# A change to a kernel

A Trainium2 kernel in Tile for eight cores. Each change is traced through the code before it is run; then its result is given, and at the end why.

## The inputs

From the reference program:

~~~python
D_MODEL = 1024
BATCH = 1
SEQ = 512
DEPTH = 1
RWKV_HEAD_DIM = 64
RWKV_HEADS = D_MODEL // (2 * RWKV_HEAD_DIM)
RWKV_WIDTH = RWKV_HEADS * RWKV_HEAD_DIM
DECAY_LORA = 64
ICLR_LORA = 64
GATE_LORA = 128
GN_EPS = 64e-5
N_DIR = 2
DA_HEAD_DIM = 64
DA_HEADS = D_MODEL // (4 * DA_HEAD_DIM)
DA_V_DIM = 2 * DA_HEAD_DIM
DA_QK_WIDTH = DA_HEADS * 2 * DA_HEAD_DIM
DA_V_WIDTH = DA_HEADS * DA_V_DIM
SUBLN_EPS = 1e-5
Q_BLOCK = 128
ROPE_THETA = 500000.0
ROPE_DIM = DA_HEAD_DIM // 4
D_FF = 4 * D_MODEL
PLE_DIM = 256
N_BRANCH = 2
RMS_EPS = 1e-6
RWKV_COLS = 3 * RWKV_WIDTH + N_DIR * DECAY_LORA + N_DIR * ICLR_LORA + GATE_LORA
DA_COLS = 2 * DA_QK_WIDTH + DA_V_WIDTH
GATE_COLS = N_BRANCH * D_MODEL
IN_COLS = RWKV_COLS + DA_COLS + GATE_COLS
kernel_name = "hybrid_rwkv7_diffattn_gated_encoder"
~~~

The reference program's inputs, by name, type and shape, before any split over the cores:

~~~text
x: bfloat16 [1, 512, 1024]
p: bfloat16 [1, 1, 512, 256]
norm_mix: bfloat16 [1, 1024]
w_in: bfloat16 [1, 1024, 5504]
shift_mu_prev: bfloat16 [1, 1920]
shift_mu_next: bfloat16 [1, 1920]
rwkv_w0: bfloat16 [1, 2, 512]
rwkv_w2: bfloat16 [1, 2, 64, 512]
rwkv_a0: bfloat16 [1, 2, 512]
rwkv_a2: bfloat16 [1, 2, 64, 512]
rwkv_g2: bfloat16 [1, 128, 512]
rwkv_k_k: bfloat16 [1, 512]
rwkv_k_a: bfloat16 [1, 512]
rwkv_r_k: bfloat16 [1, 8, 64]
rwkv_ln_w: bfloat16 [1, 512]
rwkv_ln_b: bfloat16 [1, 512]
rwkv_w_o: bfloat16 [1, 512, 1024]
da_lq1: bfloat16 [1, 64]
da_lk1: bfloat16 [1, 64]
da_lq2: bfloat16 [1, 64]
da_lk2: bfloat16 [1, 64]
da_subln_w: bfloat16 [1, 128]
da_w_o: bfloat16 [1, 512, 1024]
w_out: bfloat16 [1, 1024, 1024]
norm_ffn: bfloat16 [1, 1024]
w_ff1: bfloat16 [1, 1024, 4096]
w_ff2: bfloat16 [1, 4096, 1024]
norm_ple: bfloat16 [1, 1024]
w_ple_gate: bfloat16 [1, 1024, 1024]
w_ple_proj: bfloat16 [1, 256, 1024]
norm_final: bfloat16 [1024]
~~~

## The kernel

This version passes the check below. Parts that the changes do not touch are left out, as marked.

~~~python
import math
import numpy as np
import ml_dtypes
from concourse import mybir
import concourse.bass as bass
ALU = mybir.AluOpType
AF = mybir.ActivationFunctionType
BF = mybir.dt.bfloat16
F32 = mybir.dt.float32
ALL = ("core_a", "core_b", "hbm")
G8 = [list(range(8))]
def input_shard_spec():
    return {
        "x": (None, ALL, None),
        "p": (None, None, ALL, None),
        "rwkv_w0": (None, None, ALL),
        "rwkv_w2": (None, None, None, ALL),
        "rwkv_a0": (None, None, ALL),
        "rwkv_a2": (None, None, None, ALL),
        "rwkv_g2": (None, None, ALL),
        "rwkv_k_k": (None, ALL),
        "rwkv_k_a": (None, ALL),
# ... lines 23 to 28 left out
def _consts():
# ... lines 30 to 34 left out
    S, T = s[:, None], t[None, :]
    D = d[:, None]
# ... lines 37 to 40 left out
    for l in (1, 2, 4, 8, 16, 32):
        same = (S // (2 * l)) == (T // (2 * l))
        lo = same & ((S // l) % 2 == 1) & ((T // l) % 2 == 0)
        hi = same & ((S // l) % 2 == 0) & ((T // l) % 2 == 1)
        lv.append(np.where(D == 0, lo, hi))
        lvt.append(np.where(D == 0, hi, lo))
    ml = np.concatenate(lv, axis=1).astype(np.float32)
    mlt1 = lvt[0].astype(np.float32)
    eye2 = (S == T).astype(np.float32)
    blk = (d[:, None] == d[None, :]).astype(np.float32)
    rot = np.zeros((128, 128), np.float32)
    for o in (0, 64):
        for i in range(8):
            rot[o + i, o + i + 8] = -1.0
            rot[o + i + 8, o + i] = 1.0
    pos = np.arange(512, dtype=np.float32)
    inv = 500000.0 ** (-np.arange(0, 16, 2, dtype=np.float32) / 16)
    ang = pos[None, :] * inv[:, None]
    cosT = np.ones((128, 512), np.float32)
    sinT = np.zeros((128, 512), np.float32)
    for o in (0, 64):
        sc = 0.125 if o == 0 else 1.0
        cosT[o:o + 64] *= sc
        for h in (0, 8):
            cosT[o + h:o + h + 8] = np.cos(ang) * sc
            sinT[o + h:o + h + 8] = np.sin(ang) * sc
    one = np.ones((128, 128), np.float32)
    pieces = dict(ident=ident, m4=m4, ml=ml, mlt1=mlt1, eye2=eye2, blk=blk, rotT=rot.T, cosT=cosT, sinT=sinT, one=one)
    offs, cur, arrs = {}, 0, []
    for k, a in pieces.items():
        offs[k] = (cur, a.shape[1])
        cur += a.shape[1]
        arrs.append(a)
    big = np.concatenate(arrs, axis=1).astype(b16)
    scanm = np.ones((128, 512), np.float32)
    scanm[:64, 0::64] = 0.0
    scanm[64:, 63::64] = 0.0
    return big, offs, scanm.astype(b16)
def kernel(tc, ins, outs):
    nc = tc.nc
    PE, V, A, P, SP = nc.tensor, nc.vector, nc.scalar, nc.gpsimd, nc.sync
    ds = bass.ds
    pid = nc.partition_id()
    big, offs, scanm_np = _consts()
    big_d = nc.inline_tensor(big)
    scanm_d = nc.inline_tensor(scanm_np)
    CE = math.exp(-0.5)
    with tc.sbuf_pool(name="sb", bufs=1) as sb, tc.psum_pool(name="ps", bufs=1) as pp:
        GROUPS = {
            "s0": ("loA", "hA"), "s1": ("hT", "f2_0"), "s2": ("w_gtb", "w_ff"), "s6": ("w_rw", "w_pg"), "s7": ("w_out", "fin"),
            "b0": ("thw", "lnv", "x1"), "b1": ("lw", "x2"), "b2": ("I_", "x3"), "b4": ("junk", "oo"),
            "d0": ("twd", "dq", "x1g"), "d1": ("tha", "n1_sq"), "d2": ("na", "x2g"), "d3": ("kf", "n2_sq"), "d4": ("sqk", "rv", "sq3"),
            "d5": ("dgk", "x3g"), "d6": ("kT", "mg"), "d7": ("warm", "mb"), "d8": ("prk",), "d10": ("e3", "yo"),
            "d11": ("sgd",), "f0": ("AM", "f1"), "f1": ("PTs", "fR0"), "t1": ("t1", "lno"), "t2": ("t2", "oR"),
            "zu": ("xn", "ZU"), "g0": ("ZR", "f2_1"), "g1": ("ZV", "f2_2"),
        }
        TAGS = {n: g for g, ns in GROUPS.items() for n in ns}
        ROT = {"Xr": 4, "Tmr": 4, "Umr": 4, "pe": 4, "u": 2, "dm": 4}
        def T(name, shape, dt=BF, rot=None):
            if rot:
                return sb.tile(shape, dt, name=name, tag=rot, bufs=ROT[rot])
            return sb.tile(shape, dt, name=name, tag=TAGS.get(name, name))
        def PS(tag, shape=(128, 512), dt=F32):
            return pp.tile(list(shape), dt, name="ps_" + tag, tag=tag, bufs={"r": 5, "o": 3}[tag])
        def nosync(after, before):
            tc.add_manual_dep(after.ins, before.ins.name,
                              mybir.DependencyInfo(mybir.DependencyClass.NoSync, mybir.DependencyReason.DATA), reason="order")
        tanhs = []
        def ld(dst, src, eng=SP):
            return eng.dma_start(out=dst, in_=src)
        def after(later, first):
            tc.add_manual_dep(later.ins, first.ins.name,
                              mybir.DependencyInfo(mybir.DependencyClass.Sync, mybir.DependencyReason.DATA), reason="queue")
            return later
        ET = mybir.EngineType
        with tc.manual_schedule(engines={ET.PE, ET.DVE, ET.Activation, ET.SP}):
            warm = T("warm", [128, 512])
            V.memset(warm[:], 0.0)
            psw = PS("o")
            for i in range(9):
                PE.matmul(psw[:], warm[:, 0:128], warm[:], start=True, stop=True)
            cst = T("cst", [128, big.shape[1]])
            pa = T("pa", [15, 128])
            pa2 = T("pa2", [24, 128])
            pb = T("pb", [15, 64])
            w_rw = T("w_rw", [128, 8, 832])
            w_lora, w_k, w_rv = w_rw[:, :, 0:384], w_rw[:, :, 384:448], w_rw[:, :, 448:576]
            w_qk, w_dv = w_rw[:, :, 576:704], w_rw[:, :, 704:832]
            wv = ins["w_in"][0].rearrange("(k p) f -> p k f", p=128)
            mup, mun = ins["shift_mu_prev"], ins["shift_mu_next"]
            x_own = T("x_own", [64, 1024])
            w2b = T("w2b", [128, 128])
            a2b = T("a2b", [128, 128])
            w2s = T("w2s", [128, 64])
            a2s = T("a2s", [128, 64])
            g2 = T("g2", [128, 64])
            ld(x_own[:], ins["x"][0])
            ld(cst[:, 0:128], big_d[:, 0:128], A)
            ld(pa[0:8, :], ins["norm_mix"][0].rearrange("(a b) -> a b", b=128), A)
            ld(pb[0:3, :], mup[0, 0:1536].rearrange("(a b) -> a b", b=512)[:, ds(pid * 64, 64)])
# ... lines 141 to 154 left out
            C = {k: cst[:, o:o + n] for k, (o, n) in offs.items()}
# ... lines 156 to 161 left out
            V.memset(a2b[:], 0.0)
            ones = T("ones", [128, 128])
            V.memset(ones[:], 1.0)
            ones32 = T("ones32", [64, 128], F32)
            V.memset(ones32[:], 1.0)
# ... lines 167 to 181 left out
            def pad(name, M=128):
                u = T(name, [128, 514], rot="u")
                V.memset(u[0:M, 0:1], 0.0)
                V.memset(u[0:M, 513:514], 0.0)
                return u
# ... lines 187 to 190 left out
            A.activation(junk[:], x_own[:], AF.Square, accum_out=ss[:])
            V.tensor_scalar(ss[:], ss[:], 1.0 / 1024, 1e-6, op0=ALU.mult, op1=ALU.add)
            P.tensor_tensor(rs[:], ss[:], nhalf[0:64, 0:1], op=ALU.pow)
            ps = PS("o", (128, 8), BF)
# ... lines 195 to 200 left out
            V.memset(epsc[:, 2:3], 1e-5)
            xn = T("xn", [64, 1024])
            V.tensor_scalar(xn[:], x_own[:], rs[:], None, op0=ALU.mult)
            ps = PS("r", (128, 512), BF)
            for k in range(8):
                PE.transpose(ps[:, k * 64:(k + 1) * 64], xn[:, k * 128:(k + 1) * 128], ident[0:64, 0:64])
            hO = T("hO", [128, 8, 64])
            V.tensor_tensor(hO[:], ps[:].rearrange("p (k f) -> p k f", k=8),
# ... lines 209 to 211 left out
            lo = T("lo", [128, 192])
            with tc.collective(replica_groups=G8, shared_outs=[hT[:], loA[:]], sems=2) as cc:
                r0, r1 = cc.sems
                i0 = cc.remote_dma_broadcast_einops(hT[:], hO[:].rearrange("p k f -> p (k f)"), remote_sem=r0, repeat="R p f -> S p R f")
                ps = PS("r", (128, 192))
                for j in range(3):
# ... lines 218 to 220 left out
                lo_ev = A.copy(lo[:], ps[:])
                i1 = cc.remote_dma_broadcast_einops(loA[:], lo[:], remote_sem=r1, repeat="R p f -> S p R f")
                cc.wait_inc(r0, i0, acquire=[hT[:]])
                cc.wait_inc(r1, i1, acquire=[loA[:]])
            hTv = hT[:].rearrange("p r (k t) -> p r k t", k=8)
            loV = loA[:].rearrange("p r (j t) -> p r j t", j=3)
# ... lines 227 to 231 left out
            ld(cst[:, 128:], big_d[:, 128:])
            ld(g2[:], ins["rwkv_g2"][0])
            w_gtb = T("w_gtb", [128, 8, 1024])
            w_gta = T("w_gta", [128, 8, 1024])
            def wload(name, cols, k=8, src=None):
                t = T(name, [128, k, cols])
                ld(t[:], src)
                return t
# ... lines 240 to 251 left out
            w_pp = wload("w_pp", 1024, 2, src=ins["w_ple_proj"][0].rearrange("(k p) f -> p k f", p=128))
            w_do = wload("w_do", 1024, 4, src=ins["da_w_o"][0].rearrange("(k p) f -> p k f", p=128))
            w_ro = wload("w_ro", 1024, 4, src=ins["rwkv_w_o"][0].rearrange("(k p) f -> p k f", p=128))
            w_out = T("w_out", [128, 8, 1024])
# ... lines 256 to 266 left out
            for k in range(8):
                PE.transpose(ps[:, k * 64:k * 64 + 64], x_own[:, k * 128:k * 128 + 128], ident[0:64, 0:64])
            psw = PS("o")
            for i in range(5):
                PE.matmul(psw[:], warm[:, 0:128], warm[:], start=True, stop=True)
            xT = T("xT", [128, 512])
            A.copy(xT[:], ps[:])
            MUP = {"wd": 8, "ad": 9, "gd": 10, "r": 40, "k": 41, "v": 42}
            MUN = {"wd": 11, "ad": 12, "gd": 13, "r": 43, "k": 44, "v": 45}
            KK, KA, LNW, LNB, RK, SUB, GF, GP, GO = 50, 51, 52, 53, 54, 14, 0, 8, 16
            c0 = T("c0", [128, 12], F32)
            V.tensor_tensor(c0[:, 0:3], pc[:, 8:11], pc[:, 11:14], op=ALU.add)
            V.tensor_tensor(c0[:, 3:6], pc[:, 40:43], pc[:, 43:46], op=ALU.add)
            V.tensor_scalar(c0[:, 0:6], c0[:, 0:6], -1.0, 1.0, op0=ALU.mult, op1=ALU.add)
            C0 = {"wd": 0, "ad": 1, "gd": 2, "r": 3, "k": 4, "v": 5}
            hp = T("hp", [128, 8], F32)
# ... lines 283 to 285 left out
            V.tensor_scalar(hp[:, 2:3], pc[:, KA:KA + 1], 0.5, None, op0=ALU.mult)
            V.tensor_scalar(hp[:, 3:4], pc[:, KA:KA + 1], -0.5, 1.0, op0=ALU.mult, op1=ALU.add)
            V.tensor_tensor(hp[:, 5:6], pc[:, KK:KK + 1], pc[:, KK:KK + 1], op=ALU.mult)
            V.tensor_scalar(hp[:, 4:5], pc[:, SUB:SUB + 1], 0.8, None, op0=ALU.mult)
            def cols(nm, sl):
                return (c0[sl, C0[nm]:C0[nm] + 1], pc[sl, MUP[nm]:MUP[nm] + 1], pc[sl, MUN[nm]:MUN[nm] + 1])
            def diag3(nm, base=None):
                out = []
                for j, col in enumerate(cols(nm, slice(0, 128))):
                    t = T(f"dg_{nm}{j}", [128, 128])
                    V.tensor_scalar(t[:], (ident if base is None else base[:]), col, None, op0=ALU.mult)
                    out.append(t[:])
                return out
            def diag_dup(nm):
                out = []
                for j, col in enumerate(cols(nm, slice(0, 64))):
                    t = T(f"dg_{nm}{j}", [64, 128])
                    V.tensor_scalar(t[:].rearrange("p (a b) -> p a b", a=2),
                                    ident[0:64, 0:64].unsqueeze(1).to_broadcast([64, 2, 64]), col, None, op0=ALU.mult)
                    out.append(t[:])
                return out
            dg = {"wd": diag3("wd"), "k": diag_dup("k")}
            for d in range(2):
                o = slice(d * 64, d * 64 + 64)
                V.tensor_copy(a2b[o, o], a2s[o, :])
                V.tensor_copy(w2b[o, o], w2s[o, :])
            dg["ad"] = diag3("ad", a2b)
            dg["r"] = diag_dup("r")
            dg["v"] = []
            for j, col in enumerate(cols("v", slice(64, 128))):
                t = T(f"dg_v{j}", [128, 64])
                V.tensor_scalar(t[64:128, :], ident[64:128, 64:128], col, None, op0=ALU.mult)
                dg["v"].append(t[64:128, :])
            dg["gd"] = diag3("gd")
            rkw = T("rkw", [128, 64])
            V.tensor_scalar(rkw[:], ones[:, 0:64], pc[:, RK:RK + 1], None, op0=ALU.mult)
            cen = T("cen", [64, 64])
            V.tensor_tensor(cen[:], ident[0:64, 0:64], m64[:], op=ALU.subtract)
            def proj_mm(ps, w, ks, M=128):
                for k in ks:
                    PE.matmul(ps[0:M, :].rearrange("p (r t) -> p r t", r=8), w[:, k, :], hTv[:, :, k, :],
                              start=(k == 0), stop=(k == 7))
            def shift(u, mats, rows, ps):
                for j, o in enumerate((1, 0, 2)):
                    PE.matmul(ps, mats[j], u[rows, o:o + 512], start=(j == 0), stop=(j == 2))
            def shift_lo(j, mats, tag="r"):
                ps = PS(tag)
                pv = ps[:].rearrange("p (r t) -> p r t", r=8)
                PE.matmul(pv, mats[0], loV[:, :, j, :], start=True, stop=False)
                PE.matmul(pv[:, :, 1:64], mats[1], loV[:, :, j, 0:63], start=False, stop=False)
                PE.matmul(pv[:, 1:8, 0:1], mats[1], loV[:, 0:7, j, 63:64], start=False, stop=False)
                PE.matmul(pv[:, :, 0:63], mats[2], loV[:, :, j, 1:64], start=False, stop=False)
                PE.matmul(pv[:, 0:7, 63:64], mats[2], loV[:, 1:8, j, 0:1], start=False, stop=True)
                return ps
            def ch(t):
                return t[:].rearrange("p (n c) -> p n c", n=8)
# ... lines 342 to 347 left out
            ps_k = PS("r")
            shift(u_k, dg["k"], slice(0, 64), ps_k[:])
            ps_z = PS("r")
            PE.matmul(ps_z[0:64, :], w2b[:, 0:64], twd[:], start=True, stop=True)
# ... lines 352 to 358 left out
            lw = T("lw", [128, 512], F32)
            V.tensor_scalar(lw[:], thw[:], -0.5 * CE, -0.5 * CE, op0=ALU.mult, op1=ALU.add)
            ps_a = shift_lo(1, dg["ad"])
            tha = T("tha", [128, 512])
# ... lines 363 to 365 left out
            for t4 in range(4):
                PE.matmul(ps4[:, t4:t4 + 1], sqk[:, t4 * 128:t4 * 128 + 128], ones[0:64, 0:1], start=True, stop=True)
            proj_mm(ps_rv, w_rv, range(8))
            rk4 = T("rk4", [128, 4], F32)
            V.tensor_scalar(rk4[:], ps4[:], 1e-24, None, op0=ALU.max)
            rk_pow = P.tensor_tensor(rk4[:], rk4[:], nhalf[:], op=ALU.pow)
            I_ = T("I_", [128, 512], F32)
            V.tensor_tensor_scan(I_[:], scanm[:], lw[:], 0.0, op0=ALU.mult, op1=ALU.add)
            na = T("na", [128, 512])
            V.tensor_scalar(na[:], tha[:], -0.5, -0.5, op0=ALU.mult, op1=ALU.add)
            e3 = T("e3", [128, 512])
            If, Ir = I_[0:64, :], I_[64:128, ::-1]
# ... lines 378 to 382 left out
            WC = T("WC", [128, 8], F32)
# ... lines 384 to 389 left out
            ps_b = PS("r")
            PE.matmul(ps_b[:], ones[:], dgk[:].rearrange("p a b -> p (a b)"), start=True, stop=True)
            proj_mm(ps_q, w_qk, range(3, 7))
            ZR = T("ZR", [128, 8, 2, 64])
# ... lines 394 to 397 left out
            V.tensor_tensor(nbt[:], kkn[:], nbt[:], op=ALU.mult)
            hv = [slice(0, 64), slice(64, 128)]
            iv = [E1[0:64, :, 1:65], E1[64:128, :, 0:64]]
            ev = [E1[0:64, :, 0:64], E1[64:128, :, 1:65]]
            for h in hv:
                V.tensor_tensor(ZR[h, :, 0, :], ch(kkn)[h], ev[hv.index(h)], op=ALU.mult)
            rT = T("rT", [128, 512])
            ps_r = PS("r")
            shift(u_rv, dg["r"], slice(0, 64), ps_r[:])
            A.copy(rT[:], ps_r[:])
            vT = T("vT", [64, 512])
            qk = T("qk", [128, 512])
            sgd = T("sgd", [128, 512])
            def quads(h):
                for j in range(4):
                    for lo_, hi in ((0, 64), (64, 128)):
                        yield j, h * 4 + j, lo_, hi, slice(j * 64, j * 64 + 64)
            def each():
                for n in range(8):
                    for d in range(2):
                        yield n, d * 64, d * 64 + 64
            def c4(ap):
                return ap.rearrange("p (n c) -> p n c", n=4)
            def bc(c, n=8):
                return c.unsqueeze(1).to_broadcast([128, n, 64])
            eye = C["eye2"]
            strict, incl = C["m4"][:, 0:64], C["m4"][:, 64:128]
            AB = T("AB", [128, 8, 64])
# ... lines 426 to 436 left out
            def seed(h):
                hs = slice(h * 4, h * 4 + 4)
                pA, pB = pAB[h]
                V.tensor_tensor(AB[:, hs], c4(pA[:]), bc(strict, 4), op=ALU.mult)
                V.tensor_tensor(Tm[:, hs], c4(pB[:]), bc(C["ml"][:, 0:64], 4), op=ALU.mult)
                V.tensor_tensor(Tm[:, hs], Tm[:, hs], bc(eye, 4), op=ALU.add)
                V.transpose(Um[:, hs].rearrange("p n c -> p (n c)"), Tm[:, hs].rearrange("p n c -> p (n c)"))
# ... lines 444 to 460 left out
            AM = T("AM", [128, 8, 3, 64])
            ZV = T("ZV", [128, 8, 2, 64])
# ... lines 463 to 468 left out
            S = {}
            def flat(t):
                return t[:].rearrange("p n c -> p (n c)")
            def f_r():
                for h in hv:
                    P.tensor_tensor(ZR[h, :, 1, :], ch(rT)[h], iv[hv.index(h)], op=ALU.mult)
                P.tensor_tensor(prk[:], rT[:], kd[:], op=ALU.mult)
            def f_q():
                proj_mm(ps_q, w_qk, range(7, 8))
                A.copy(qk[:], ps_q[:])
            def f_rope():
                ps = PS("o")
                PE.matmul(ps[:], C["rotT"], qk[:], start=True, stop=True)
                V.tensor_tensor(t2[:], ps[:], C["sinT"], op=ALU.mult)
                P.tensor_tensor(t1[:], qk[:], C["cosT"], op=ALU.mult)
                P.tensor_tensor(qr[:], t1[0:64, :], t2[0:64, :], op=ALU.add)
                P.tensor_tensor(kr[:], t1[64:128, :], t2[64:128, :], op=ALU.add)
            def f_dv(ks):
                def f():
                    if ks[0] == 0:
                        S["dv"] = PS("o")
                    proj_mm(S["dv"], w_dv, ks)
                    if ks[-1] == 7:
                        A.copy(vdT[:], S["dv"][:])
                return f
            def f_dvt():
                ps = PS("r", (128, 512), BF)
                for tt in range(4):
                    PE.transpose(ps[:, tt * 128:tt * 128 + 128], vdT[:, tt * 128:tt * 128 + 128], ident)
                V.tensor_copy(vd[:].rearrange("p a b -> p (a b)"), ps[:])
            def f_am(i, src, idx, mask):
                def f():
                    ps = PS("r")
                    for n, lo_, hi in each():
                        PE.matmul(ps[lo_:hi, n * 64:n * 64 + 64], src[lo_:hi, n * 64:n * 64 + 64], ZR[lo_:hi, n, idx, :],
                                  start=True, stop=True)
                    V.tensor_tensor(AM[:, :, i, :], ch(ps), bc(mask), op=ALU.mult)
                return f
            def f_vt():
                ps = PS("r")
                for n, lo_, hi in each():
                    PE.matmul(ps[lo_:hi, n * 64:n * 64 + 64], vT[:, n * 64:n * 64 + 64], cen[:], start=True, stop=True)
                A.copy(flat(Vt), ps[:])
            def f_tr(dst, src):
                def f():
                    ps = PS("r", (128, 512), BF)
                    for n, lo_, hi in each():
                        PE.transpose(ps[lo_:hi, n * 64:n * 64 + 64], src(n, lo_, hi), ident[lo_:hi, lo_:hi])
                    A.copy(dst, ch(ps))
                return f
            def f_akv():
                ps = PS("r")
                for n, lo_, hi in each():
                    PE.matmul(ps[lo_:hi, n * 64:n * 64 + 64], AM[lo_:hi, n, 1, :], Vt[lo_:hi, n, :], start=True, stop=True)
                A.copy(ZV[:, :, 1, :], ch(ps))
            def f_gd():
                ps = shift_lo(2, dg["gd"], "o")
                A.activation(sgd[:], ps[:], AF.Tanh, scale=0.5)
                P.tensor_scalar(sgd[:], sgd[:], 0.5, 0.5, op0=ALU.mult, op1=ALU.add)
            def f_g2():
                ps = PS("r")
                PE.matmul(ps[0:64, :], g2[:], sgd[:], start=True, stop=True)
                A.copy(gT[:], ps[0:64, :])
            def f_bon():
                ps = PS("o")
                PE.matmul(ps[0:64, :], rkw[:], prk[:], start=True, stop=True)
                V.tensor_tensor(bon[:], ps[0:64, :], vT[:], op=ALU.mult)
            def f_sc(qt):
                def f():
                    S["s", qt] = PS("o")
                    PE.matmul(S["s", qt][:], qr[:, qt * 128:qt * 128 + 128], kr[:], start=True, stop=True)
                return f
            def f_mx(qt):
                def f():
                    mx = S["x", qt] = T(f"mx{qt}", [128, 1], F32)
                    V.reduce_max(mx[:], S["s", qt][:], axis=mybir.AxisListType.X)
                    V.tensor_scalar(mx[:], mx[:], -1.0, None, op0=ALU.mult)
                return f
            def f_ex(qt):
                def f():
                    pe = S["p", qt] = T(f"pe{qt}", [128, 512], rot="pe")
                    sm = S["m", qt] = T(f"sm{qt}", [128, 1], F32)
                    A.activation(pe[:], S["s", qt][:], AF.Exp, bias=S["x", qt][:], accum_out=sm[:])
                return f
            def f_nm(qt):
                def f():
                    sm = S["m", qt]
                    V.reciprocal(sm[:], sm[:])
                    dm = S["d", qt] = T(f"dm{qt}", [128, 128], rot="dm")
                    P.tensor_scalar(dm[:], ident, sm[:], None, op0=ALU.mult)
                return f
            def f_tp(qt, cp=None):
                def f():
                    ps = PS("r")
                    for kt_ in range(4):
                        PE.matmul(ps[:, kt_ * 128:kt_ * 128 + 128], S["p", qt][:, kt_ * 128:kt_ * 128 + 128], S["d", qt][:],
                                  start=True, stop=True)
                    (cp or A.copy)(PTs[:, :, qt * 128:qt * 128 + 128], ps[:].rearrange("p (a b) -> p a b", a=4))
                return f
            gates = T("gates", [128, 16, 64])
            GS = {}
            def f_gate(w, hf, i0, i1):
                def f():
                    if i0 == 0:
                        GS[hf] = PS("o")
                    ps = GS[hf]
                    for i in range(i0, i1):
                        m, k = i // 8, i % 8
                        PE.matmul(ps[:, m * 64:m * 64 + 64], w[:, k, m * 128:m * 128 + 128], hO[:, k, :], start=(k == 0), stop=(k == 7))
                    if i1 == 64 and hf:
                        f_gt(hf)
                return f
            def f_gt(hf):
                A.activation(gates[:, hf * 8:hf * 8 + 8].rearrange("p m t -> p (m t)"), GS[hf][:], AF.Tanh, scale=0.5)
            pph = T("pph", [128, 512])
            def f_pph():
                ps = PS("o", (128, 128), BF)
                for k in range(2):
                    PE.transpose(ps[:, k * 64:k * 64 + 64], p_own[:, k * 128:k * 128 + 128], ident[0:64, 0:64])
                pT = T("pT", [128, 128])
                A.copy(pT[:], ps[:])
                ps = PS("o")
                for m in range(8):
                    for k in range(2):
                        PE.matmul(ps[:, m * 64:m * 64 + 64], w_pp[:, k, m * 128:m * 128 + 128], pT[:, k * 64:k * 64 + 64],
                                  start=(k == 0), stop=(k == 1))
                A.activation(pph[:], ps[:], AF.Copy, scale=0.5)
            ls = T("ls", [128, 4], F32)
            lt = T("lt", [128, 2, 64], F32)
            def pre_ln():
                A.preload_act_table_set("natural_log_exp_and_others")
            def f_lam():
                nosync(P.tensor_tensor(lt[:], lam4[:, 0::2, :], lam4[:, 1::2, :], op=ALU.mult), kt_op)
                V.reduce_sum(ls[:, 0:2], lt[:], axis=mybir.AxisListType.X)
                A.activation(ls[:, 0:2], ls[:, 0:2], AF.Exp)
                P.tensor_tensor(ls[:, 2:3], ls[:, 1:2], ls[:, 0:1], op=ALU.subtract)
                P.tensor_scalar(ls[:, 3:4], ls[:, 2:3], -0.2, None, op0=ALU.add)
            def gb(i0, i1):
                return f_gate(w_gtb, 1, i0, i1)
            def ga(i0, i1):
                return f_gate(w_gta, 0, i0, i1)
            fills = [
                [lambda: seed(1), f_q],
                [f_tr(ZV[:, :, 0, :], lambda n, a, b: ZR[a:b, n, 0, :]), f_r, gb(0, 8)],
                [f_vt, gb(8, 18)],
                [f_am(1, kt, 0, strict), gb(18, 26)],
                [f_rope, gb(26, 34)],
                [f_akv, gb(34, 42)],
                [f_tr(NBt[:], lambda n, a, b: nbt[a:b, n * 64:n * 64 + 64]), gb(42, 50), f_lam],
                [f_tr(KTt[:], lambda n, a, b: kt[a:b, n * 64:n * 64 + 64]), f_am(2, kt, 1, incl), gb(50, 56)],
                [f_am(0, nbt, 1, incl), gb(56, 64)],
                [f_sc(0)],
            ]
            Th, Uh = [Tm[:, 0:4, :], Tm[:, 4:8, :]], [Um[:, 0:4, :], Um[:, 4:8, :]]
            def pflat(ap):
                return ap.rearrange("p n c -> p (n c)")
            for li in range(1, 6):
                for h in range(2):
                    Tc = Th[h]
                    X = T(f"X{li}_{h}", [128, 4, 64], rot="Xr")
# ... lines 629 to 651 left out
            ZU = T("ZU", [128, 8, 2, 64])
            for q in range(2):
                ps = PS("r")
                for j in range(4):
                    n = q * 4 + j
                    for lo_, hi in ((0, 64), (64, 128)):
                        PE.matmul(ps[lo_:hi, j * 128:j * 128 + 128], Uh[q][lo_:hi, j, :],
                                  ZV[lo_:hi, n].rearrange("p a b -> p (a b)"), start=True, stop=True)
                if q:
                    A.copy(ZU[:, q * 4:q * 4 + 4].rearrange("p n a b -> p (n a b)"), ps[:])
                else:
                    V.tensor_copy(ZU[:, q * 4:q * 4 + 4].rearrange("p n a b -> p (n a b)"), ps[:])
            f_gd()
            f_mx(0)()
            psg = PS("r")
            for n, lo_, hi in each():
                PE.matmul(psg[lo_:hi, n * 64:n * 64 + 64], ZU[lo_:hi, n, 0, :], NBt[lo_:hi, n, :], start=True, stop=True)
            GT = T("GT", [128, 8, 64])
            V.tensor_tensor(GT[:], ch(psg), bc(eye), op=ALU.add)
            psh = PS("r")
            for n, lo_, hi in each():
                i = (7 - n) if lo_ else n
                if i < 7:
                    PE.matmul(psh[lo_:hi, i * 64:i * 64 + 64], NBt[lo_:hi, n, :], ZU[lo_:hi, n, 1, :], start=True, stop=False)
                    PE.matmul(psh[lo_:hi, i * 64:i * 64 + 64], KTt[lo_:hi, n, :], Vt[lo_:hi, n, :], start=False, stop=True)
            H = T("H", [128, 7, 64])
            A.copy(H[:].rearrange("p n c -> p (n c)"), psh[:, 0:448])
# ... lines 679 to 681 left out
            QT = T("QT", [128, 8, 64])
            def f_qt():
                S["q"] = PS("r")
                for n, lo_, hi in each():
                    PE.matmul(S["q"][lo_:hi, n * 64:n * 64 + 64], ZU[lo_:hi, n, 0, :], AM[lo_:hi, n, 0, :], start=True, stop=True)
            def f_qt2():
                V.tensor_tensor(QT[:], ch(S["q"]), ZR[:, :, 1, :], op=ALU.add)
            oT = T("oT", [128, 512])
            def f_pv(qt):
                if qt == 0:
                    S["o"] = PS("o")
                cs = slice(qt * 128, qt * 128 + 128)
                for kt_ in range(4):
                    PE.matmul(S["o"][:, cs], vd[:, kt_, :], PTs[:, kt_, cs], start=(kt_ == 0), stop=(kt_ == 3))
                if qt == 3:
                    A.copy(oT[:], S["o"][:])
            def f_pc2():
                ps = PS("o", (128, 24), BF)
                PE.transpose(ps[:], pa2[:], ident[0:24, 0:24])
                V.tensor_copy(pc2[:], ps[:])
            pc2 = T("pc2", [128, 24], F32)
            w_ff = T("w_ff", [128, 8192])
            w_f1 = w_ff[:, 0:4096].rearrange("p (k f) -> p k f", k=8)
            w_f2 = w_ff[:, 4096:8192].rearrange("p (k f) -> p k f", k=4)
            ld(w_f1, ins["w_ff1"][0].rearrange("(k p) f -> p k f", p=128))
            def f_y(*ns):
                def f():
                    if "y" not in S:
                        S["y"] = PS("r")
                    for n in ns:
                        o = S["y"][0:64, n * 64:n * 64 + 64]
                        PE.matmul(o, ZU[:, n, 1, :], AM[:, n, 0, :], start=True, stop=False)
                        PE.matmul(o, Vt[:, n, :], AM[:, n, 2, :], start=False, stop=False)
                        PE.matmul(o, Pst[:, n, :], QT[:, n, :], start=False, stop=True)
                return f
# ... lines 717 to 741 left out
                    V.tensor_scalar(Pst[64:128, 0, :], ph[64:128], WC[64:128, i:i + 1], None, op0=ALU.mult)
                for f in steps[i]:
                    f()
            f_y(1, 6, 0, 7)()
            psy = S["y"]
            dq = T("dq", [64, 512])
            A.activation(dq[:], psy[0:64, :], AF.Square)
            f_ex(3)()
            f_dvt()
            f_nm(2)()
            f_tp(1, V.tensor_copy)()
            ps = PS("r")
            PE.matmul(ps[0:64, :], m64[:], dq[:], start=True, stop=True)
            lnv = T("lnv", [64, 512], F32)
            A.activation(lnv[:], ps[0:64, :], AF.Ln, bias=epsc[0:64, 0:1])
            rv = T("rv", [64, 512])
            A.activation(rv[:], lnv[:], AF.Exp, scale=-0.5)
            f_nm(3)()
            f_tp(2, V.tensor_copy)()
            f_bon()
            f_pv(0)
            f_tp(3)()
            f_pv(1)
            f_pv(2)
            ga(0, 12)()
            f_pv(3)
            def a2a(name, src, shape):
                t = T(name, shape)
                with tc.collective(replica_groups=G8, shared_outs=[t[:]], sems=1) as cc:
                    (r,) = cc.sems
                    inc = cc.remote_dma_broadcast_einops(t[:], src, remote_sem=r, rearrange="R p S f -> S p R f")
                    cc.wait_inc(r, inc, acquire=[t[:]])
                return t
            oR = a2a("oR", oT[:].rearrange("p (s f) -> p s f", s=8), [128, 8, 64])
            yo = T("yo", [64, 512])
            V.tensor_tensor(yo[:], psy[0:64, :], rv[:], op=ALU.mult)
            V.scalar_tensor_tensor(yo[:], yo[:], pc[0:64, LNW:LNW + 1], bon[:], op0=ALU.mult, op1=ALU.add)
            yo_ev = V.scalar_tensor_tensor(yo[:], yo[:], pc[0:64, LNB:LNB + 1], gT[:], op0=ALU.add, op1=ALU.mult)
            yR = a2a("yR", yo[:].rearrange("p (s f) -> p s f", s=8), [64, 8, 64])
            od = T("od", [128, 4, 64])
            V.scalar_tensor_tensor(od[:], oR[:, 1::2, :], ls[:, 3:4], oR[:, 0::2, :], op0=ALU.mult, op1=ALU.add)
            oq = T("oq", [128, 256])
            odf = od[:].rearrange("p a b -> p (a b)")
            V.tensor_tensor(oq[:], odf, odf, op=ALU.mult)
            ga(12, 44)()
            ps = PS("o")
            PE.matmul(ps[:, 0:256], m128[:], oq[:], start=True, stop=True)
            ga(44, 64)()
            lno = T("lno", [128, 256], F32)
            A.activation(lno[:], ps[:, 0:256], AF.Ln, bias=epsc[:, 2:3])
            A.activation(lno[:], lno[:], AF.Exp, scale=-0.5)
            A.preload_act_table_set("exp_and_others")
            f_gt(0)
            yP = T("yP", [128, 4, 64])
            V.tensor_copy(yP[0:64], yR[:, 0::2, :])
            yo_ev = V.tensor_copy(yP[64:128], yR[:, 1::2, :])
            after(ld(w_f2, ins["w_ff2"][0].rearrange("(k p) f -> p k f", p=128)), yo_ev)
            on = T("on", [128, 4, 64])
            V.scalar_tensor_tensor(on[:].rearrange("p a b -> p (a b)"), odf, hp[:, 4:5], lno[:], op0=ALU.mult, op1=ALU.mult)
            psro = PS("r")
            for m in range(8):
                for k in range(4):
                    PE.matmul(psro[:, m * 64:m * 64 + 64], w_ro[:, k, m * 128:m * 128 + 128], yP[:, k, :], start=(k == 0), stop=(k == 3))
            ps = PS("o")
            for m in range(8):
                for k in range(4):
                    PE.matmul(ps[:, m * 64:m * 64 + 64], w_do[:, k, m * 128:m * 128 + 128], on[:, k, :], start=(k == 0), stop=(k == 3))
            f_pph()
            f_pc2()
            mb = T("mb", [128, 512])
            V.scalar_tensor_tensor(mb[:], gates[:, 8:16].rearrange("p m t -> p (m t)"), 1.0, ps[:], op0=ALU.add, op1=ALU.mult)
            mg = T("mg", [128, 512])
            V.scalar_tensor_tensor(mg[:], gates[:, 0:8].rearrange("p m t -> p (m t)"), 1.0, psro[:], op0=ALU.add, op1=ALU.mult)
            V.tensor_tensor(mg[:], mg[:], mb[:], op=ALU.add)
        def small_mm(w, rhs):
            ps = PS("r")
            for m in range(8):
                for k in range(8):
                    PE.matmul(ps[:, m * 64:m * 64 + 64], w[:, k, m * 128:m * 128 + 128], rhs[:, k * 64:k * 64 + 64],
                              start=(k == 0), stop=(k == 7))
            return ps
        def meansq(name, xf):
            sq = T(name + "_sq", [128, 512])
            A.activation(sq[:], xf[:], AF.Square)
            ps = PS("o", (128, 64))
            for k in range(8):
                PE.matmul(ps[:], m1024[:], sq[:, k * 64:k * 64 + 64], start=(k == 0), stop=(k == 7))
            return ps
        def gcol(c):
            return pc2[:, c:c + 8].unsqueeze(2).to_broadcast([128, 8, 64])
        def bt(t):
            return t[:].unsqueeze(1).to_broadcast([128, 8, 64])
        x1 = T("x1", [128, 512], F32)
        x1g = T("x1g", [128, 512])
        hA = T("hA", [128, 2, 8, 256])
        with tc.collective(replica_groups=G8, shared_outs=[hA[:]], sems=2) as cc:
            incs = []
            for hf in range(2):
                ps = PS("r", (128, 256))
                hs = slice(hf * 256, hf * 256 + 256)
                for m in range(4):
                    c = (hf * 4 + m) * 128
                    for k in range(8):
                        PE.matmul(ps[:, m * 64:m * 64 + 64], w_out[:, k, c:c + 128], mg[:, k * 64:k * 64 + 64],
                                  start=(k == 0), stop=(k == 7))
                V.scalar_tensor_tensor(x1[:, hs], ps[:], 0.5, xT[:, hs], op0=ALU.mult, op1=ALU.add)
                x1g_ev = V.tensor_tensor(x1g[:, hs].rearrange("p (m t) -> p m t", m=4), x1[:, hs].rearrange("p (m t) -> p m t", m=4),
                                gcol(GF)[:, hf * 4:hf * 4 + 4, :], op=ALU.mult)
                incs.append(cc.remote_dma_broadcast_einops(hA[:, hf], x1g[:, hs], remote_sem=cc.sems[hf], repeat="R p f -> S p R f"))
            for hf in range(2):
                cc.wait_inc(cc.sems[hf], incs[hf], acquire=[hA[:, hf]])
        w_pg = T("w_pg", [128, 8, 1024])
        after(ld(w_pg[:], ins["w_ple_gate"][0].rearrange("(k p) f -> p k f", p=128)), x1g_ev)
        ps = meansq("n1", x1)
        r2 = T("r2", [128, 64], F32)
        V.tensor_scalar(r2[:], ps[:], 1e-6, None, op0=ALU.add)
        V.reciprocal(r2[:], r2[:])
        hAv = hA[:].rearrange("p h r (k t) -> p h r k t", k=4)
        f1 = T("f1", [128, 4, 512])
        pf = [PS("r") for m in range(4)]
        for hf in range(2):
            for m in range(4):
                for k in range(4):
                    PE.matmul(pf[m][:].rearrange("p (r t) -> p r t", r=8), w_f1[:, hf * 4 + k, m * 128:m * 128 + 128],
                              hAv[:, hf, :, k, :], start=(hf == 0 and k == 0), stop=(hf == 1 and k == 3))
        for m in range(4):
            A.activation(f1[:, m, :], pf[m][:], AF.Relu)
            V.tensor_tensor(f1[:, m, :], f1[:, m, :], f1[:, m, :], op=ALU.mult)
        PCS = [(0, 4), (4, 6), (6, 8)]
        fR = [T(f"fR{i}", [128, 8, (b - a) * 64]) for i, (a, b) in enumerate(PCS)]
        f2 = [T(f"f2_{i}", [128, 8, b - a, 64]) for i, (a, b) in enumerate(PCS)]
        with tc.collective(replica_groups=G8, shared_outs=[t[:] for t in fR], sems=3) as cc:
            incs = []
            for i, (a, b) in enumerate(PCS):
                for m in range(a, b):
                    ps = PS("o" if m % 2 else "r")
                    for k in range(4):
                        f_mm = PE.matmul(ps[:], w_f2[:, k, m * 128:m * 128 + 128], f1[:, k, :], start=(k == 0), stop=(k == 3))
                    if m % 2:
                        A.copy(f2[i][:, :, m - a, :], ch(ps))
                    else:
                        V.tensor_copy(f2[i][:, :, m - a, :], ch(ps))
                incs.append(cc.remote_dma_broadcast_einops(fR[i][:], f2[i][:].rearrange("p s m t -> p s (m t)"),
                                                           remote_sem=cc.sems[i], rearrange="R p S f -> S p R f"))
            for i in range(3):
                cc.wait_inc(cc.sems[i], incs[i], acquire=[fR[i][:]])
        x2g = T("x2g", [128, 512])
        x2 = T("x2", [128, 512], F32)
        x2p = T("x2p", [128, 512], F32)
        sq2 = T("n2_sq", [128, 512])
        ps2 = PS("o", (64, 4))
        pg = [PS("r", (128, 256)) for _ in range(2)]
        def v4(ap):
            return ap.rearrange("p (m t) -> p m t", m=4)
        for i, (a, b) in enumerate(PCS):
            hs = slice(a * 64, b * 64)
            w = (b - a) * 64
            ps = PS("o", (128, w))
            for r in range(8):
                mm = PE.matmul(ps[:], ident, fR[i][:, r, :], start=(r == 0), stop=(r == 7))
                if r == 0:
                    nosync(mm, f_mm)
            def vm(ap):
                return ap.rearrange("p (m t) -> p m t", t=64)
            V.tensor_tensor(vm(x2[:, hs]), vm(ps[:]), r2[:].unsqueeze(1).to_broadcast([128, b - a, 64]), op=ALU.mult)
            V.tensor_tensor(x2[:, hs], x2[:, hs], x1[:, hs], op=ALU.add)
            A.activation(sq2[:, hs], x2[:, hs], AF.Square)
            V.tensor_tensor(vm(x2g[:, hs]), vm(x2[:, hs]), gcol(GP)[:, a:b, :], op=ALU.mult)
            P.tensor_tensor(x2p[:, hs], x2[:, hs], pph[:, hs], op=ALU.add)
            for mh in range(2):
                for m in range(4):
                    for k in range(a, b):
                        c = (mh * 4 + m) * 128
                        PE.matmul(pg[mh][:, m * 64:m * 64 + 64], w_pg[:, k, c:c + 128], x2g[:, k * 64:k * 64 + 64],
                                  start=(k == 0 and m == 0), stop=(k == 7 and m == 3))
                if mh == 0:
                    for k in range(a, b):
                        PE.matmul(ps2[:, 0:1], sq2[:, k * 64:k * 64 + 64], m1024[:, 0:1], start=(k == 0), stop=(k == 7))
        lr1 = T("lr1", [64, 1], F32)
        V.tensor_scalar(lr1[:], ps2[:, 0:1], 1e-6, None, op0=ALU.add)
        P.tensor_tensor(lr1[:], lr1[:], nhalf[0:64, 0:1], op=ALU.pow)
        lrd = T("lrd", [64, 64], F32)
        V.tensor_scalar(lrd[:], ident[0:64, 0:64], lr1[:], None, op0=ALU.mult)
        ps = PS("o", (128, 64))
        PE.matmul(ps[:], ones32[:], lrd[:], start=True, stop=True)
        lr = T("lr", [128, 64], F32)
        A.copy(lr[:], ps[:])
        tg = T("tg", [128, 512])
        x3 = T("x3", [128, 512])
        sq3 = T("sq3", [128, 512])
        x3g = T("x3g", [128, 512])
        ps3 = PS("o", (64, 4))
        pt = [PS("r", (64, 512), BF) for _ in range(2)]
        hss = [slice(0, 256), slice(256, 512)]
        for mh, hs in enumerate(hss):
            V.tensor_tensor(v4(tg[:, hs]), v4(pg[mh][:]), lr[:].unsqueeze(1).to_broadcast([128, 4, 64]), op=ALU.mult)
            A.activation(tg[:, hs], tg[:, hs], AF.Tanh, scale=0.5)
        for mh, hs in enumerate(hss):
            V.tensor_tensor(tg[:, hs], tg[:, hs], pph[:, hs], op=ALU.mult)
            V.tensor_tensor(x3[:, hs], tg[:, hs], x2p[:, hs], op=ALU.add)
            A.activation(sq3[:, hs], x3[:, hs], AF.Square)
            V.tensor_tensor(v4(x3g[:, hs]), v4(x3[:, hs]), gcol(GO)[:, mh * 4:mh * 4 + 4, :], op=ALU.mult)
            for k in range(mh * 4, mh * 4 + 4):
                PE.matmul(ps3[:, 0:1], sq3[:, k * 64:k * 64 + 64], m1024[:, 0:1], start=(k == 0), stop=(k == 7))
            for k in range(4):
                PE.transpose(pt[mh][:, k * 128:k * 128 + 128], x3g[:, (mh * 4 + k) * 64:(mh * 4 + k) * 64 + 64], ident)
        r3 = T("r3", [64, 1], F32)
        V.tensor_scalar(r3[:], ps3[:, 0:1], 1e-6, None, op0=ALU.add)
        P.tensor_tensor(r3[:], r3[:], nhalf[0:64, 0:1], op=ALU.pow)
        oo = T("oo", [64, 2, 512])
        fin = T("fin", [64, 2, 8, 512])
        with tc.collective(replica_groups=G8, shared_outs=[fin[:]], sems=2) as cc:
            V.tensor_scalar(oo[:, 0, :], pt[0][:], r3[:], None, op0=ALU.mult)
            A.activation(oo[:, 1, :], pt[1][:], AF.Copy, scale=r3[:])
            incs = [cc.remote_dma_broadcast_einops(fin[:, h], oo[:, h], remote_sem=cc.sems[h], repeat="R p f -> S p R f") for h in range(2)]
            for h in range(2):
                cc.wait_inc(cc.sems[h], incs[h], acquire=[fin[:, h]])
        ov = outs[0][0].rearrange("(r t) (h f) -> t h r f", r=8, h=2)
        for h in range(2):
            SP.dma_start(out=ov[:, h], in_=fin[:, h])
~~~

## The check

Each version is built for the chip and then run in the instruction-level simulator with its race detector on. The run must end, and the outputs must be finite and agree with the reference within bounds. A version can fail by a data race, a semaphore race, a deadlock, NaN or inf, wrong values, a read of memory that it has not written, or a refusal by the build. The simulator fills memory that was never written with NaN and refuses most reads of bytes that still belong to an earlier tile. Tile gives a tile its slot at its first write; tiles of one tag take their slots in the order in which the code first writes them, while other ready work may be reordered; a deadlock over slots is found when the kernel is built.

## Change 1, to the kernel above

~~~diff
--- before.py
+++ after.py
@@ -92,7 +92,7 @@
             "d0": ("twd", "dq", "x1g"), "d1": ("tha", "n1_sq"), "d2": ("na", "x2g"), "d3": ("kf", "n2_sq"), "d4": ("sqk", "rv", "sq3"),
             "d5": ("dgk", "x3g"), "d6": ("kT", "mg"), "d7": ("warm", "mb"), "d8": ("prk",), "d10": ("e3", "yo"),
             "d11": ("sgd",), "f0": ("AM", "f1"), "f1": ("PTs", "fR0"), "t1": ("t1", "lno"), "t2": ("t2", "oR"),
-            "zu": ("xn", "ZU"), "g0": ("ZR", "f2_1"), "g1": ("ZV", "f2_2"),
+            "zu": ("xn", "ZU"), "g0": ("ZR", "f2_1"), "g1": ("ZV", "f2_2"), "gg2": ("Vt", "f2_3"), "gg3": ("NBt", "fR2"), "gg4": ("KTt", "fR3"),
         }
         TAGS = {n: g for g, ns in GROUPS.items() for n in ns}
         ROT = {"Xr": 4, "Tmr": 4, "Umr": 4, "pe": 4, "u": 2, "dm": 4}
@@ -784,6 +784,9 @@
             odf = od[:].rearrange("p a b -> p (a b)")
             V.tensor_tensor(oq[:], odf, odf, op=ALU.mult)
             ga(12, 44)()
+            psw = PS("r")
+            for i in range(4):
+                PE.matmul(psw[:], ones[:], oT[:], start=True, stop=True)
             ps = PS("o")
             PE.matmul(ps[:, 0:256], m128[:], oq[:], start=True, stop=True)
             ga(44, 64)()
@@ -802,17 +805,21 @@
             for m in range(8):
                 for k in range(4):
                     PE.matmul(psro[:, m * 64:m * 64 + 64], w_ro[:, k, m * 128:m * 128 + 128], yP[:, k, :], start=(k == 0), stop=(k == 3))
-            ps = PS("o")
-            for m in range(8):
-                for k in range(4):
-                    PE.matmul(ps[:, m * 64:m * 64 + 64], w_do[:, k, m * 128:m * 128 + 128], on[:, k, :], start=(k == 0), stop=(k == 3))
+            gv = gates[:].rearrange("p m t -> p (m t)")
+            mg = T("mg", [128, 512])
+            mb = T("mb", [128, 512])
+            V.scalar_tensor_tensor(mg[:], gv[:, 0:512], 1.0, psro[:], op0=ALU.add, op1=ALU.mult)
+            for h in range(2):
+                ps = PS("r", (128, 256))
+                hs = slice(h * 256, h * 256 + 256)
+                for m in range(4):
+                    for k in range(4):
+                        c = (h * 4 + m) * 128
+                        PE.matmul(ps[:, m * 64:m * 64 + 64], w_do[:, k, c:c + 128], on[:, k, :], start=(k == 0), stop=(k == 3))
+                V.scalar_tensor_tensor(mb[:, hs], gv[:, 512 + h * 256:768 + h * 256], 1.0, ps[:], op0=ALU.add, op1=ALU.mult)
+                V.tensor_tensor(mg[:, hs], mg[:, hs], mb[:, hs], op=ALU.add)
             f_pph()
             f_pc2()
-            mb = T("mb", [128, 512])
-            V.scalar_tensor_tensor(mb[:], gates[:, 8:16].rearrange("p m t -> p (m t)"), 1.0, ps[:], op0=ALU.add, op1=ALU.mult)
-            mg = T("mg", [128, 512])
-            V.scalar_tensor_tensor(mg[:], gates[:, 0:8].rearrange("p m t -> p (m t)"), 1.0, psro[:], op0=ALU.add, op1=ALU.mult)
-            V.tensor_tensor(mg[:], mg[:], mb[:], op=ALU.add)
         def small_mm(w, rhs):
             ps = PS("r")
             for m in range(8):
@@ -833,44 +840,44 @@
             return t[:].unsqueeze(1).to_broadcast([128, 8, 64])
         x1 = T("x1", [128, 512], F32)
         x1g = T("x1g", [128, 512])
-        hA = T("hA", [128, 2, 8, 256])
-        with tc.collective(replica_groups=G8, shared_outs=[hA[:]], sems=2) as cc:
+        hA = T("hA", [128, 4, 8, 128])
+        with tc.collective(replica_groups=G8, shared_outs=[hA[:]], sems=4) as cc:
             incs = []
-            for hf in range(2):
-                ps = PS("r", (128, 256))
-                hs = slice(hf * 256, hf * 256 + 256)
-                for m in range(4):
-                    c = (hf * 4 + m) * 128
+            for q in range(4):
+                ps = PS("o", (128, 128))
+                hs = slice(q * 128, q * 128 + 128)
+                for m in range(2):
+                    c = (q * 2 + m) * 128
                     for k in range(8):
                         PE.matmul(ps[:, m * 64:m * 64 + 64], w_out[:, k, c:c + 128], mg[:, k * 64:k * 64 + 64],
                                   start=(k == 0), stop=(k == 7))
                 V.scalar_tensor_tensor(x1[:, hs], ps[:], 0.5, xT[:, hs], op0=ALU.mult, op1=ALU.add)
-                x1g_ev = V.tensor_tensor(x1g[:, hs].rearrange("p (m t) -> p m t", m=4), x1[:, hs].rearrange("p (m t) -> p m t", m=4),
-                                gcol(GF)[:, hf * 4:hf * 4 + 4, :], op=ALU.mult)
-                incs.append(cc.remote_dma_broadcast_einops(hA[:, hf], x1g[:, hs], remote_sem=cc.sems[hf], repeat="R p f -> S p R f"))
-            for hf in range(2):
-                cc.wait_inc(cc.sems[hf], incs[hf], acquire=[hA[:, hf]])
+                x1g_ev = V.tensor_tensor(x1g[:, hs].rearrange("p (m t) -> p m t", m=2), x1[:, hs].rearrange("p (m t) -> p m t", m=2),
+                                         gcol(GF)[:, q * 2:q * 2 + 2, :], op=ALU.mult)
+                incs.append(cc.remote_dma_broadcast_einops(hA[:, q], x1g[:, hs], remote_sem=cc.sems[q], repeat="R p f -> S p R f"))
+            for q in range(4):
+                cc.wait_inc(cc.sems[q], incs[q], acquire=[hA[:, q]])
         w_pg = T("w_pg", [128, 8, 1024])
         after(ld(w_pg[:], ins["w_ple_gate"][0].rearrange("(k p) f -> p k f", p=128)), x1g_ev)
         ps = meansq("n1", x1)
         r2 = T("r2", [128, 64], F32)
         V.tensor_scalar(r2[:], ps[:], 1e-6, None, op0=ALU.add)
         V.reciprocal(r2[:], r2[:])
-        hAv = hA[:].rearrange("p h r (k t) -> p h r k t", k=4)
+        hAv = hA[:].rearrange("p h r (k t) -> p h r k t", k=2)
         f1 = T("f1", [128, 4, 512])
         pf = [PS("r") for m in range(4)]
-        for hf in range(2):
+        for hf in range(4):
             for m in range(4):
-                for k in range(4):
-                    PE.matmul(pf[m][:].rearrange("p (r t) -> p r t", r=8), w_f1[:, hf * 4 + k, m * 128:m * 128 + 128],
-                              hAv[:, hf, :, k, :], start=(hf == 0 and k == 0), stop=(hf == 1 and k == 3))
+                for k in range(2):
+                    PE.matmul(pf[m][:].rearrange("p (r t) -> p r t", r=8), w_f1[:, hf * 2 + k, m * 128:m * 128 + 128],
+                              hAv[:, hf, :, k, :], start=(hf == 0 and k == 0), stop=(hf == 3 and k == 1))
         for m in range(4):
             A.activation(f1[:, m, :], pf[m][:], AF.Relu)
             V.tensor_tensor(f1[:, m, :], f1[:, m, :], f1[:, m, :], op=ALU.mult)
-        PCS = [(0, 4), (4, 6), (6, 8)]
+        PCS = [(0, 4), (4, 6), (6, 7), (7, 8)]
         fR = [T(f"fR{i}", [128, 8, (b - a) * 64]) for i, (a, b) in enumerate(PCS)]
         f2 = [T(f"f2_{i}", [128, 8, b - a, 64]) for i, (a, b) in enumerate(PCS)]
-        with tc.collective(replica_groups=G8, shared_outs=[t[:] for t in fR], sems=3) as cc:
+        with tc.collective(replica_groups=G8, shared_outs=[t[:] for t in fR], sems=4) as cc:
             incs = []
             for i, (a, b) in enumerate(PCS):
                 for m in range(a, b):
@@ -883,7 +890,7 @@
                         V.tensor_copy(f2[i][:, :, m - a, :], ch(ps))
                 incs.append(cc.remote_dma_broadcast_einops(fR[i][:], f2[i][:].rearrange("p s m t -> p s (m t)"),
                                                            remote_sem=cc.sems[i], rearrange="R p S f -> S p R f"))
-            for i in range(3):
+            for i in range(4):
                 cc.wait_inc(cc.sems[i], incs[i], acquire=[fR[i][:]])
         x2g = T("x2g", [128, 512])
         x2 = T("x2", [128, 512], F32)
~~~

### Trace

1. The hunks in order.
 - `GROUPS`: new tags `gg2` (Vt, f2_3), `gg3` (NBt, fR2), `gg4` (KTt, fR3).
 - Four matmuls into a new `psw = PS("r")`, reading `ones` and `oT`.
 - The `w_do` product is split into two `PS("r", (128, 256))` tiles; `mg` is written before `mb`; `f_pph()` and `f_pc2()` move after the sums.
 - `hA` becomes [128, 4, 8, 128], with 4 semaphores and a loop over `q` in `PS("o", (128, 128))`.
 - `hAv` takes k=2, and the `pf` loop makes four trips of two k.
 - `PCS` gets four pieces, so there are four `fR`, four `f2` and `sems=4`.
 - The wait loop runs over 4.

2. Tags. `f2_3` is [128, 8, 1, 64], 1024 B per partition. `fR2` and `fR3` are [128, 8, 64], also 1024 B. The declarations of Vt, NBt and KTt are left out, but their use with `n` in 0..7 and 64 columns fits eight blocks of 64. Is an old tile still wanted when the new one takes its slot? NBt and KTt are last read by `psg` and `psh`; Vt is last read by `f_y`, finished at `f_y(1, 6, 0, 7)()`. The new tiles are first written later in the code. No old tile needs a later tile to finish, so no slot cycle forms. Space falls: `fR2` had 2048 B of its own, while `g1` keeps ZV's 2048 B.

3. Could a peer write into `fR2` while this core still reads NBt? Remote bytes land in `fR[i][:]`, which is listed in `shared_outs=[t[:] for t in fR]`. The list comprehension includes the new `fR3`, so all four buffers are declared to the collective. The source of piece 3 cannot exist until the peer's f1 does, and that needs `hA` pieces from every core, sent after each core's `mg`. On this core `mg` follows `yR`, from `yo`, which reads `psy`; `psy` depends through Pst on H, and H comes from `psh`, KTt and NBt's last reader. So the data chain itself puts every peer's write after the reads, which closes the suspicion.

4. Warm-up matmuls. `ones` is [128, 128], set by `V.memset(ones[:], 1.0)`; `oT` is [128, 512], filled whole by `A.copy(oT[:], S["o"][:])`. The output is 512 fp32, one bank. `oT` is concurrently read by its remote DMA, and two reads do not conflict. Is a slot of "r" free? Earlier holders are `psy`, freed by the `yo` multiply, and the `f_tp` tiles, freed by copies placed earlier in code. None of those copies waits on `psw`. Nothing reads `psw`, so its slot goes free after PE's last write.

5. Does `psw` disturb the open gate group? `ga(12, 44)` stops at i=43, that is m=5, k=3, and `ga(44, 64)` resumes at k=4 without `start`. The Trainium skill's PSUM page says that a first matmul clears written-bits over its own 2 KiB bank in the quadrants it writes. GS[0] is in an "o" tile and `psw` in another live tile, hence another bank, so m=5 keeps its partial sum.

6. Mixing. `gv` is [128, 1024]. `gv[:, 0:512]` is blocks 0..7, filled by `f_gt(0)`, which is issued before `psro`. For h=0 the slice is 512:768, for h=1 it is 768:1024; these are blocks 8..11 and 12..15, matching `c = (h * 4 + m) * 128`. Their writer is `f_gate` with hf=1 at `gb(56, 64)`. Each `scalar_tensor_tensor` has one PSUM tensor input, legal for VectorE. `mg[:, hs]` is updated over exactly its own range.

7. Slots and order in this part. "r" holds psro, h0 and h1: three of five. PE issues psro, h0, h1; VectorE reads psro, then h0, then h1. `on` is issued on VectorE before the first of these reads, so PE's wait for `on` does not depend on a later VectorE instruction. `mg` takes d6 from kT and `mb` d7 from warm; swapping their order touches different tags. Do the moved functions still write before use? `pc2` is written by `f_pc2()`, before `gcol(GF)` in the x1 loop; `pph` is read only at `x2p`. Both still precede.

8. The x1 loop. q=0 covers columns 0:128 and weight blocks 0, 1; q=1 covers 128:256; q=3 covers 384:512 and blocks 6, 7. `gcol(GF)[:, 6:8, :]` is [128, 2, 64], as is the rearranged x1 slice. Four "o" tiles use three slots: q=3 waits for q=0's read by the x1 operation, which does not need q=3. In each bank m=0 finishes k=7 before m=1 starts, so the clear harms nothing. `hA` occupies 4·8·128·2 = 8192 B, as before (2·8·256·2).

9. Semaphores of `hA`. Piece q increments `cc.sems[q]`, and the four waits use the same index and its own `incs[q]`; `acquire` covers all of `hA`. No two pieces share a semaphore, which is the DMA page's rule for transfers in flight. The ready handling inside the collective is not printed; the shown calls keep one increment and one wait per piece.

10. FFN input. `hAv[:, hf, :, k, :]` is [128, 8, 64] and pairs with `w_f1[:, hf * 2 + k]`: (0,0) gives block 0, (1,1) gives 3, (3,1) gives 7. One start and one stop are given per `pf[m]`, each a separate bank. The four pf tiles leave one "r" slot. Output m=0 takes it after f1; later ones follow the Relu reads.

11. FFN output. m=6 is even: "r", VectorE writes `f2[2][:, :, 0, :]`. m=7 is odd: "o", ScalarE writes `f2[3][:, :, 0, :]`. Each piece is broadcast after its own evacuations. `for i in range(4)` waits on all four; a loop left at 3 would have missed `fR3`, but it was changed.

12. The consumer enumerates `PCS`. For i=2, hs is 384:448 and w=64; for i=3, 448:512. `vm` gives one block of 64, and r2 is broadcast to [128, 1, 64]. The pg group starts at k=0, m=0 and stops in i=3 at k=7, m=3; other columns find cleared bits and overwrite first. Does anything else enter a pg or ps2 bank between? They are separate live tiles. In "o", ps2 holds one slot while four `ps` rotate in two, each freed by the x2 multiply. x2, sq2, x2g and x2p are covered in all 512 columns.

13. Weighing. Shapes, indices and waits agree in every hunk. The riskiest access is the remote write into NBt's and KTt's old slots, closed by `shared_outs=[t[:] for t in fR]` and the data chain of step 3. What remains open is the unprinted tile declarations and the builder's acceptance of four semaphores in one collective. The expected result is a pass.

Verdict before the run: it passes the check (chance of passing: 87 in 100).

### Result

The version passed the check.

## Why change 1 passed

A near version deadlocked:

~~~text
concourse.bass_interp.DeadlockException: Deadlock detected!
Tile Vt_525 (needed by I-647, InstTensorCopy from kernel.py::511) is waiting for a slot of tag 'g2' of pool 'sb' (bufs=1); all of that tag's slots are held by g2_133.
Tile w_ff_1106 (needed by I-1107, InstDMACopy from kernel.py::110) is waiting for a slot of tag 's2' of pool 'sb' (bufs=1); all of that tag's slots are held by w_gtb_254.
If the tiles on a line above must be live at the same time, raise bufs= for their tag or give some of them another tag.
Core 0, ins I-669, InstTensorCopy from kernel.py::647 deadlocked waiting for instruction I-647, InstTensorCopy from kernel.py::511 to start in instruction I-669
[cut]
~~~

From that version to this one:

~~~diff
--- before.py
+++ after.py
@@ -93,5 +93,5 @@
             "d5": ("dgk", "x3g"), "d6": ("kT", "mg"), "d7": ("warm", "mb"), "d8": ("prk",), "d10": ("e3", "yo"),
             "d11": ("sgd",), "f0": ("AM", "f1"), "f1": ("PTs", "fR0"), "t1": ("t1", "lno"), "t2": ("t2", "oR"),
-            "zu": ("xn", "ZU"), "g0": ("ZR", "f2_1"), "g1": ("ZV", "f2_2"), "g2": ("Vt", "f2_3"), "g3": ("NBt", "fR2"), "g4": ("KTt", "fR3"),
+            "zu": ("xn", "ZU"), "g0": ("ZR", "f2_1"), "g1": ("ZV", "f2_2"), "gg2": ("Vt", "f2_3"), "gg3": ("NBt", "fR2"), "gg4": ("KTt", "fR3"),
         }
         TAGS = {n: g for g, ns in GROUPS.items() for n in ns}
~~~

The change holds because its new tag names are unused by any printed tile. Without `rot`, `T` takes `TAGS.get(name, name)` as tag, so a tile outside `GROUPS` uses its own name, and tiles of one tag share a slot with `bufs=1`. That rule is in the code.

`T("g2", [128, 64])`, the gate weight, therefore owns tag `g2`. The near version used `"g2": ("Vt", "f2_3")`, which put Vt into that slot; this version's `"gg2": ("Vt", "f2_3")` does not.

The message says Vt_525, needed by I-647, waits for tag `g2`, held by g2_133. I-647 is likely `A.copy(flat(Vt), ps[:])` in `f_vt`. The weight is released only after `f_g2` reads it with `sgd`. `sgd` is first written by `f_gd`, whose ScalarE Tanh comes after that ScalarE copy in the code, and `tc.manual_schedule` lists `ET.Activation`, so ScalarE issues its instructions in the order written. Hence the cycle.

The second message line, w_ff_1106 waiting for w_gtb_254, is likely a consequence: `w_gtb` is read by the later `gb` fills. For `g3` and `g4` no tile of that name is printed. By the check's rules a deadlock over slots is found when the kernel is built; this version was built and its run passed.

The trace in hindsight. The forecast was right. Step 2 bore on the deciding place: it followed Vt, NBt and KTt to their last reads and found no slot cycle. It never compared the new tag names with the default tag of `T("g2", ...)`, the place where the near version broke, and step 13 named the remote write into the old slots as riskiest instead. Step 7 is false where it says that `pph` is read only at `x2p`: the multiply of `tg` by `pph[:, hs]` reads it too, but that read also comes after `f_pph()`, so the step's conclusion stands. Step 4's list of "r" holders is incomplete: it leaves out the tile of the `m64` product, which the `Ln` activation frees earlier in the code. Steps 2 and 13 rested on the left-out declarations of Vt, NBt and KTt, step 9 on unprinted ready handling. The pass settles, for the simulator, the doubts over those declarations and over four semaphores in one collective; the chip was not run.

To carry over. When a change adds a slot tag to a table whose lookup falls back to the tile's own name, compare each new tag with every tile name, and trace the last reader of any tile already holding it.
